# A change to a kernel

A Trainium2 kernel in raw Bass. Each change is traced through the code before it is run; then its result is given, and at the end why.

## The inputs

From the reference program:

~~~python
D_MODEL = 1024
BATCH = 1
SEQ = 512
DEPTH = 2
MLA_HEADS = 8
MLA_Q_LORA = 256
MLA_KV_LORA = 128
MLA_NOPE = 64
MLA_ROPE = 32
MLA_V = 64
DIFF_HEADS = 8
DIFF_HEAD_DIM = 32
DIFF_ROT = DIFF_HEAD_DIM // 4
DIFF_QK = DIFF_HEADS * 2 * DIFF_HEAD_DIM
DIFF_V = DIFF_HEADS * 2 * DIFF_HEAD_DIM
SSM_GROUP = 16
SSM_GROUPS = 32
SSM_WIDTH = SSM_GROUP * SSM_GROUPS
SSM_STATE = 64
N_BRANCH = 3
IN_WIDTH = MLA_Q_LORA + MLA_KV_LORA + MLA_ROPE + 2 * DIFF_QK + DIFF_V + SSM_WIDTH + N_BRANCH * D_MODEL
ROPE_THETA = 500000.0
Q_BLOCK = 128
N_EXPERTS = 32
N_GROUPS = 8
EXPERTS_PER_GROUP = N_EXPERTS // N_GROUPS
TOP_K = 2
EXPERT_FF = 512
MOE_BLOCK = 128
DN_ALPHA = (2 * DEPTH) ** 0.25
DN_BETA = (8 * DEPTH) ** -0.25
LN_EPS = 1e-5
RMS_EPS = 1e-6
kernel_name = "hybrid_mla_diff_s5_moe_deepnorm"
~~~

The reference program's inputs, by name, type and shape:

~~~text
x: float32 [1, 512, 1024]
positions: int32 [1, 512]
w_in: float32 [2, 1024, 5536]
b_gate: float32 [2, 3, 1024]
mla_q_norm: float32 [2, 256]
mla_w_uq: float32 [2, 256, 768]
mla_kv_norm: float32 [2, 128]
mla_w_ukv: float32 [2, 128, 1024]
mla_w_out: float32 [2, 512, 1024]
diff_lambda: float32 [2, 4, 32]
diff_subln: float32 [2, 64]
diff_w_out: float32 [2, 512, 1024]
ssm_a_re: float32 [2, 32, 64]
ssm_a_im: float32 [2, 32, 64]
ssm_log_dt: float32 [2, 32]
ssm_b_re: float32 [2, 32, 64, 16]
ssm_b_im: float32 [2, 32, 64, 16]
ssm_c_re: float32 [2, 32, 16, 64]
ssm_c_im: float32 [2, 32, 16, 64]
ssm_d: float32 [2, 512]
ssm_w_glu: float32 [2, 512, 2048]
w_o: float32 [2, 1024, 1024]
ln_gain: float32 [2, 2, 1024]
ln_bias: float32 [2, 2, 1024]
router_w: float32 [1024, 32]
router_bias: float32 [32]
moe_w_gate: float32 [2, 32, 1024, 512]
moe_w_up: float32 [2, 32, 1024, 512]
moe_w_down: float32 [2, 32, 512, 1024]
~~~

## The kernel

This version passes the check below. Parts that the changes do not touch are left out, as marked.

~~~python
import math
from contextlib import ExitStack
import numpy as np
import concourse.bass as bass
from concourse import mybir
F32 = mybir.dt.float32
I32 = mybir.dt.int32
U32 = mybir.dt.uint32
ALU = mybir.AluOpType
ACT = mybir.ActivationFunctionType
AXX = mybir.AxisListType.X
P = 128
BANK = 512
DEPTH = 2
SEQ = 512
D_MODEL = 1024
TT = SEQ // P
KD = D_MODEL // P
Q_LORA, KV_LORA, ROPE_A, NOPE, V_DIM = 256, 128, 32, 64, 64
HEADS = 8
# ... lines 21 to 25 left out
OFF_SSM = OFF_DIFF + 3 * DIFF_COLS
SSM_W, GROUP, GROUPS, STATES = 512, 16, 32, 64
OFF_GATE = OFF_SSM + SSM_W
STILES = GROUPS * STATES // P
FINE = 32
COARSE = SEQ // FINE
DOUBLINGS = 10
EXPERTS, EGROUPS, EPER, FF = 32, 8, 4, 512
# ... lines 34 to 39 stand in the diff
THETA = 500000.0
NEG = -1e30
# ... lines 42 to 77 left out
def layer_table():
    li = np.array([0.8 - 0.6 * math.exp(-0.3 * l) for l in range(DEPTH)])
# ... lines 80 to 86 stand in the diff
    lora_ready=(1, 0, 0, 0, 0, 0),
    q_ready=(0, 2, 0, 0, 0, 0), kv_ready=(0, 2, 0, 0, 0, 0), diff_copied=(0, 2, 0, 0, 0, 0),
    diff_ready=(0, 2, 0, 0, 0, 0), max_ready=(0, 6, 0, 0, 0, 0), mix_ready=(0, 8, 0, 0, 0, 0),
    oa_ready=(0, 2, 0, 0, 0, 0), pads_ready=(0, 1, 0, 0, 0, 0), rot_ready=(0, 4, 0, 0, 0, 0),
    scan_ready=(0, 4, 0, 0, 0, 0), h_ready=(0, 4, 0, 0, 0, 0),
# ... lines 92 to 97 stand in the diff
for _b in range(7):
    RAISED[f"full{_b}"] = RAISED[f"b{_b}"]
    RAISED[f"free{_b}"] = RAISED[f"b{_b}"]
RAISED["free7"] = RAISED["b7"]
def at(name, phase, n, step=0):
    v = n
    for k, (ph, steps) in enumerate(STEPS.items()):
        if ph == phase:
            return v + step * RAISED[name][k]
        v += steps * RAISED[name][k]
class Chain:
    def __init__(self, eng, sem):
        self.eng, self.sem, self.n = eng, sem, 0
    def reset(self):
        self.eng.sem_clear(self.sem)
        self.n = 0
    def add(self, ins):
        ins.then_inc(self.sem, 1)
        self.n += 1
        return ins
    def wait(self):
        if self.n:
            self.eng.wait_ge(self.sem, self.n)
    def then(self, ins):
        self.add(ins)
        self.wait()
def build(nc, t_in, consts, layer_consts, out):
    ctx = ExitStack()
    sb = ctx.enter_context(nc.sbuf_tensor("sb", [P, 53100], F32))
    psum = ctx.enter_context(nc.psum_tensor("psum", [P, 8, BANK], F32))
    pos_i = ctx.enter_context(nc.sbuf_tensor("pos_i", [P, TT], I32))
    row_x = [ctx.enter_context(nc.sbuf_tensor(f"row_x{i}", [P, 1], U32)) for i in range(2)]
    row_y = [ctx.enter_context(nc.sbuf_tensor(f"row_y{i}", [P, 1], U32)) for i in range(2)]
    row_none = ctx.enter_context(nc.sbuf_tensor("row_none", [P, 1], U32))
# ... lines 132 to 137 stand in the diff
            self.at, self.end = start, end
        def take(self, *dims):
            n = int(np.prod(dims))
            v = sb[:, self.at:self.at + n]
            self.at += n
            assert self.at <= self.end, (self.at, self.end)
            if len(dims) > 1:
                names = "abcd"[:len(dims)]
                spec = " ".join(names)
                v = v.rearrange(f"p ({spec}) -> p {spec}", **dict(zip(names, dims)))
            return v
# ... lines 149 to 152 left out
    ident, ones = const("ident"), const("ones")
    xT = kept.take(KD, SEQ)
    uT = kept.take(4, SEQ)
    yT = kept.take(4, SEQ)
    x_at = kept.at
# ... lines 158 to 170 left out
    a1 = Area(base, 53100)
    wd = a1.take(2, KD, 3 * P)
# ... lines 173 to 178 stand in the diff
    radius, phi = a1.take(STILES), a1.take(STILES)
    bbar = a1.take(2, STILES, GROUP)
    c_nat = a1.take(2, 4, STATES)
# ... lines 182 to 198 left out
    a3 = Area(heads_at, 53100)
    q_h, k_h, v_h = a3.take(TT, 96), a3.take(TT, 96), a3.take(TT, 64)
# ... lines 201 to 207 stand in the diff
    soft = a3.take(12, TT)
    pads = Area(x_at + 2048, x_at + 4096).take(4, 512)
    bT, cT = a3.take(2, 512), a3.take(2, 4, 32)
# ... lines 211 to 228 stand in the diff
    a6 = Area(base, 53100)
    e_down = [a6.take(KF, D_MODEL) for _ in range(2)]
    xg = [a6.take(D_MODEL) for _ in range(2)]
# ... lines 232 to 252 left out
    def sem(name):
        sems[name] = ctx.enter_context(nc.semaphore(name))
        return sems[name]
    setup_in = sem("setup_in")
    setup_ang = sem("setup_ang")
    setup_trig = sem("setup_trig")
    setup_zero = sem("setup_zero")
    layer_first = sem("layer_first").num
    full = [sem(f"full{b}") for b in range(8)]
    free = [sem(f"free{b}") for b in range(8)]
    L = {n: sem(n) for n in RAISED if n[0:4] not in ("full", "free") and not (n[0] == "b" and n[1:].isdigit())}
# ... lines 264 to 272 stand in the diff
    score_ready, pick_ready, slots_ready, xmid_ready = (sem(n) for n in ("score_ready", "pick_ready", "slots_ready", "xmid_ready"))
    layer_last = sem("layer_last").num
    pass_first = sem("pass_first").num
    STAGES = ("idx", "x0", "x1", "gate", "up", "h", "y0", "y1")
    efull = {b: sem(f"efull_{b}") for b in STAGES}
    efree = {b: sem(f"efree_{b}") for b in STAGES}
    ebank = {b: k for k, b in enumerate(STAGES)}
    sel_ready, he_ready, silu_ready, rows_ready = sem("sel_ready"), sem("he_ready"), sem("silu_ready"), sem("rows_ready")
    eg_in, eu_in, ed_in = ([sem(f"{n}_in{i}") for i in range(2)] for n in ("eg", "eu", "ed"))
    pass_last = sem("pass_last").num
    gathered = [sem(f"gathered{i}") for i in range(2)]
    scattered = [sem(f"scattered{i}") for i in range(2)]
    arr = {n: sem(f"arrive_{n}") for n in ("layer", "moe", "pass", "passed", "end")}
    go = {n: sem(f"go_{n}") for n in ("layer", "moe", "pass", "passed", "end")}
    tick = sem("tick")
    chains = {n: sem(f"chain_{n}") for n in ("pe", "act", "dve", "pool")}
    out_done = sem("out_done")
# ... lines 290 to 293 left out
    def host(sp, name, clears, start=True):
# ... lines 295 to 300 left out
    def claim(pe, b, phase, u, step=0):
        v = at(f"free{b}", phase, u, step)
        if not (isinstance(v, int) and v == 0):
            pe.wait_ge(free[b], v)
    def filled(eng, b, phase, u, step=0):
        eng.wait_ge(full[b], at(f"full{b}", phase, u + 1, step))
# ... lines 307 to 312 stand in the diff
    S3 = lambda v, *shape: v.to_broadcast(list(shape))
    ctx.enter_context(nc.allow_non_contiguous_dma(reason="small parameters, a number for each partition"))
    block = ctx.enter_context(nc.Block())
    @block.sync
    def _(sp):
        sp.dma_start(cst, consts).then_inc(setup_in, 16)
        sp.dma_start(x_tok, tok3(x_d[0])).then_inc(setup_in, 16)
        sp.dma_start(pos_i[:], t_in["positions"].rearrange("a (t p) -> p (a t)", p=P)).then_inc(setup_in, 16)
        sp.dma_start(router_w, rows(t_in["router_w"])).then_inc(setup_in, 16)
        sp.dma_start(router_b, bcast(t_in["router_bias"])).then_inc(setup_in, 16)
        sp.wait_ge(setup_in, 80)
        with sp.Fori(0, DEPTH) as l:
            host(sp, "layer", [range(layer_first, layer_last + 1), go["moe"], go["end"]])
            wl = w_in[l]
# ... lines 327 to 342 left out
            sp.dma_start(w_ssm, rows(wl[:, OFF_SSM:OFF_SSM + SSM_W])).then_inc(wssm_in, 16)
            for dst, src in loads:
                sp.dma_start(dst, src).then_inc(small_in, 16)
            sp.dma_start(w_mla, rows(wl[:, 0:MLA_COLS])).then_inc(wmla_in, 16)
            sp.dma_start(uq, rows(t_in["mla_w_uq"][l])).then_inc(wuq_in, 16)
# ... lines 348 to 384 stand in the diff
            filled(sp, 5, "merge", 1, 1)
            sp.wait_ge(L["merged_ready"], at("merged_ready", "merge", 12, 1))
            sp.dma_start(ln_g, bcast(t_in["ln_gain"][l][0])).then_inc(ln_in, 16)
            sp.dma_start(ln_b, bcast(t_in["ln_bias"][l][0])).then_inc(ln_in, 16)
            sp.dma_start(ln2_g, bcast(t_in["ln_gain"][l][1])).then_inc(ln2_in, 16)
            sp.dma_start(ln2_b, bcast(t_in["ln_bias"][l][1])).then_inc(ln2_in, 16)
            def expert_loads(w, names, q):
                for i in range(2):
                    sp.dma_start(w[i], rows(t_in[names[0]][l][2 * q + i])).then_inc(names[1][i], 16)
# ... lines 394 to 399 left out
            sp.dma_start(tok3(x_mid), x_tok).then_inc(xmid_ready, 16)
# ... lines 401 to 403 left out
            with sp.Fori(0, PASSES) as ps:
                with sp.If(most_chosen > ps * SLOTS):
# ... lines 406 to 409 left out
                    with sp.Fori(1, PAIRS) as q:
                        sp.wait_ge(efull["gate"], q)
# ... lines 412 to 429 left out
    def _(pe):
        ch = Chain(pe, chains["pe"])
        pe.wait_ge(setup_in, 80)
        with pe.Fori(0, DEPTH) as l:
# ... lines 434 to 442 left out
            for c in range(4):
# ... lines 444 to 448 left out
                mm.then_inc(full[c], 1)
            pe.wait_ge(wmla_in, 16)
            for t in range(TT):
                for k in range(KD):
                    mm = pe.matmul(psum[:, 4 + t, 0:MLA_COLS], xT[:, k, t * P:(t + 1) * P], w_mla[:, k, :], start=(k == 0), stop=(k == KD - 1))
                mm.then_inc(full[4 + t], 1)
            pe.wait_ge(L["lora_ready"], 1)
            for j in range(3):
# ... lines 457 to 459 left out
                mm.then_inc(full[j], 1)
# ... lines 461 to 463 left out
            with pe.Fori(0, 4) as c:
                par_w = c % 2
                pe.wait_ge(L["pads_ready"], at("pads_ready", "heads", 1, c))
                for i in range(4):
                    claim(pe, 6, "heads", i, c)
                    for j in range(4):
                        mm = pe.transpose(psum[:, 6, j * P:(j + 1) * P], pads[:, i, j * P:(j + 1) * P], ident)
                    mm.then_inc(full[6], 1)
                for hh in range(2):
                    h = 2 * c + hh
                    u4, u5, u6, us = 7 * hh, 7 * hh, 4 + 8 * hh, 3 * hh
                    claim(pe, 4, "heads", u4, c)
                    for t in range(TT):
                        for k in range(2):
                            mm = pe.matmul(psum[:, 4, t * 96:(t + 1) * 96], loraT[:, k, t * P:(t + 1) * P],
                                           uq[:, k, bass.ds(h * 96, 96)], start=(k == 0), stop=(k == 1))
                    mm.then_inc(full[4], 1)
# ... lines 481 to 484 left out
                    mm.then_inc(full[5], 1)
                    if hh == 0:
                        pe.wait_ge(L["wd_ready"], at("wd_ready", "heads", 1, c))
                    for i, b in enumerate((6, 4)):
# ... lines 489 to 494 left out
                        mm.then_inc(full[b], 1)
                    pe.wait_ge(L["q_ready"], at("q_ready", "heads", hh + 1, c))
# ... lines 497 to 499 left out
                    mm.then_inc(full[5], 1)
                    pe.wait_ge(L["kv_ready"], at("kv_ready", "heads", hh + 1, c))
# ... lines 502 to 504 left out
                    mm.then_inc(full[6], 1)
                    def scores(q, k, u):
                        for t in range(TT):
# ... lines 508 to 527 stand in the diff
                    emptied(pe, 6, "heads", u6 + 1, c)
                    scores(qT[0:96, :], kT[0:96, :], 0)
                    pe.wait_ge(L["diff_ready"], at("diff_ready", "heads", hh + 1, c))
                    for i, b, u in ((0, 4, u4 + 2), (1, 5, u5 + 2)):
# ... lines 532 to 535 left out
                        mm.then_inc(full[b], 1)
                    for j in range(2):
                        for i in range(2):
                            claim(pe, 6, "heads", u6 + 2 + 2 * j + i, c)
                            if hh == 0 and j == 0 and i == 0:
                                emptied(pe, 6, "heads", 3, c)
# ... lines 542 to 552 stand in the diff
                        pe.wait_ge(L["h_ready"], at("h_ready", "heads", tile + 1, c))
                        if tile == 0:
                            claim(pe, 7, "heads", 0, c)
                        for i in range(2):
                            mm = pe.matmul(psum[32 * tile:32 * tile + 32, 7, :], cT[:, i, tile, :], hst[:, tile % 2, i, :],
# ... lines 558 to 563 stand in the diff
                pe.wait_ge(L["oa_ready"], at("oa_ready", "heads", 2, c))
                claim(pe, 4, "heads", 14, c)
                for t in range(TT):
                    mm = pe.transpose(psum[:, 4, t * P:(t + 1) * P], oa_tok[:, t, :], ident)
                mm.then_inc(full[4], 1)
            for i in range(4):
                claim(pe, i, "join", 0)
                for t in range(TT):
                    pe.wait_ge(L["ob_ready"], at("ob_ready", "join", t + 1))
                    mm = pe.transpose(psum[:, i, t * P:(t + 1) * P], ob_tok[:, t, 2 * i:2 * i + 2, :].rearrange("p a b -> p (a b)"), ident)
                mm.then_inc(full[i], 1)
            for i in range(4):
                emptied(pe, i, "join", 0)
# ... lines 577 to 595 stand in the diff
                            for k in range(4):
                                mm = pe.matmul(psum[:, 4 + b, :], src[:, k, tok], wy[3][:, k, :], start=(k == 0), stop=(k == 3))
                            mm.then_inc(full[4 + b], 1)
# ... lines 599 to 601 left out
                        mm.then_inc(full[2 + b], 1)
            for k in range(KD):
                claim(pe, k, "tail", 0)
                for t in range(TT):
                    pe.wait_ge(L["merged_ready"], at("merged_ready", "merge", 9 + t, 1))
                    mm = pe.transpose(psum[:, k, t * P:(t + 1) * P], merged[:, t, k * P:(k + 1) * P], ident)
                mm.then_inc(full[k], 1)
            for k in range(KD):
                emptied(pe, k, "tail", 0)
            pe.wait_ge(wo_in, 16)
            for t in range(TT):
                for n in range(2):
# ... lines 614 to 616 left out
                    mm.then_inc(full[b], 1)
            for k in range(KD):
# ... lines 619 to 622 left out
                mm.then_inc(full[k], 1)
# ... lines 624 to 637 left out
            with pe.Fori(0, PASSES) as ps:
                with pe.If(most_chosen > ps * SLOTS):
# ... lines 640 to 656 left out
                    def product(stage, lhs, chunks, w, cols):
                        for k in range(chunks):
                            for i in range(2):
                                half = slice(i * SLOTS, (i + 1) * SLOTS)
# ... lines 661 to 694 left out
    def _(act):
        ch = Chain(act, chains["act"])
        copy = lambda o, i: act.copy(o, i)
# ... lines 698 to 700 left out
        with act.Fori(0, DEPTH) as l:
# ... lines 702 to 729 left out
            for j in range(3):
                filled(act, j, "front", 2)
                copy(loraT[:, j, :], psum[:, j, :]).then_inc(free[j], 1)
            with act.Fori(0, 4) as c:
                ch.reset()
                for i in range(2):
                    filled(act, 6, "heads", i, c)
                    copy(bT[:, i, :], psum[:, 6, :]).then_inc(free[6], 1)
                for i in range(2):
                    filled(act, 6, "heads", 2 + i, c)
                    for j in range(4):
                        ins = copy(cT[:, i, j, :], psum[:, 6, j * 160:j * 160 + 32])
                        if j < 3:
                            ch.add(ins)
                    ins.then_inc(free[6], 1)
                for hh in range(2):
                    u4, u5, u6, us = 7 * hh, 7 * hh, 4 + 8 * hh, 3 * hh
                    filled(act, 5, "heads", u5, c)
                    kv = psum[:, 5, :].rearrange("p (t n) -> p t n", t=TT)
                    if hh == 0:
                        act.wait_ge(krope_ready, 1)
                    ch.add(copy(k_h[:, :, 0:NOPE], kv[:, :, 0:NOPE]))
                    ch.add(copy(k_h[:, :, NOPE:96], krope))
                    copy(v_h, kv[:, :, NOPE:P]).then_inc(free[5], 1)
                    act.drain().then_inc(L["kv_ready"], 1)
                    for i, b in enumerate((6, 4)):
                        filled(act, b, "heads", (u6, u4 + 1)[i], c)
                        copy(d_h[:, 2 * i:2 * i + 2, :], psum[:, b, 0:384].rearrange("p (t n) -> p t n", t=2)).then_inc(free[b], 1)
                    act.drain().then_inc(L["diff_copied"], 1)
                    filled(act, 5, "heads", u5 + 1, c)
                    copy(qT[0:96, :], psum[0:96, 5, :]).then_inc(free[5], 1)
                    filled(act, 4, "heads", u4 + 2, c)
                    copy(dqT[0:64, :], psum[0:64, 4, :]).then_inc(free[4], 1)
                    def take_bu(j):
                        tile = 2 * hh + j
                        for i in range(2):
                            filled(act, 6, "heads", u6 + 2 + 2 * j + i, c)
                            copy(bu[:, tile % 2, i, :], psum[:, 6, :]).then_inc(free[6], 1)
# ... lines 768 to 785 stand in the diff
                filled(act, 4, "heads", 14, c)
                act.wait_ge(x_saved, 16)
                copy(oaT[:, bass.ds(c, 1), :].rearrange("p a n -> p (a n)"), psum[:, 4, :]).then_inc(free[4], 1)
            ch.reset()
            act.wait_ge(L["rms_mean"], at("rms_mean", "join", 1))
            act.activation(ms_b, ms_b, ACT.Sqrt).then_inc(L["rms_root"], 1)
# ... lines 792 to 809 stand in the diff
                    act.activation(st[:, t, 14:15], st[:, t, 13:14], ACT.Sqrt).then_inc(L["ln_root"], 1)
            for k in range(0, KD, 2):
                filled(act, k, "tail", 0)
                copy(xT[:, k, :], psum[:, k, :]).then_inc(free[k], 1)
            roots(ln_st, "tail")
            for k in range(0, KD, 2):
                filled(act, k, "tail", 2)
                copy(xT[:, k, :], psum[:, k, :]).then_inc(free[k], 1)
            filled(act, 0, "tail", 3)
            act.activation(sc, psum[:, 0, 0:TT * EXPERTS].rearrange("p (t e) -> p t e", t=TT), ACT.Sigmoid).then_inc(free[0], 1)
            meet(act, "moe")
            most_chosen = act.value_load(most[0:1, 0:1], min_val=0, max_val=SEQ)
            with act.Fori(0, PASSES) as ps:
                with act.If(most_chosen > ps * SLOTS):
                    meet(act, "pass")
                    def take_x(q):
                        act.wait_ge(efull["x0"], q + 1)
                        copy(xgT[:, 0:4, :].rearrange("p a b -> p (a b)"), psum[:, ebank["x0"], :]).then_inc(efree["x0"], 1)
                    take_x(0)
                    with act.Fori(0, PAIRS // 2) as two:
                        for par in range(2):
                            q = two * 2 + par
                            act.wait_ge(efull["gate"], q + 1)
                            act.wait_ge(efree["up"], q + 1)
                            act.activation(silu, psum[:, ebank["gate"], :], ACT.Silu).then_inc(efree["gate"], 1)
                            take_x(q + 1)
                            act.wait_ge(efull["h"], q + 1)
                            copy(hT.rearrange("p a b -> p (a b)"), psum[:, ebank["h"], :]).then_inc(efree["h"], 1)
# ... lines 838 to 845 left out
    def _(v):
        ch = Chain(v, chains["dve"])
        tt, ts, stt = v.tensor_tensor, v.tensor_scalar, v.scalar_tensor_tensor
# ... lines 849 to 853 left out
        ch.then(stt(out=rope_ang[:, 0], in0=rope_ang[:, 1], scalar=-PI_HI, in1=rope_ang[:, 0], op0=ALU.mult, op1=ALU.add))
        ch.then(stt(out=rope_ang[:, 0], in0=rope_ang[:, 1], scalar=-PI_LO, in1=rope_ang[:, 0], op0=ALU.mult, op1=ALU.add))
# ... lines 856 to 866 left out
        with v.Fori(0, DEPTH) as l:
# ... lines 868 to 898 left out
            ch.add(tt(krope[:, :, 0:16], rtmp[:, 0, :, 0:16], rtmp[:, 1, :, 16:32], ALU.subtract))
            ch.then(tt(krope[:, :, 16:32], rtmp[:, 0, :, 16:32], rtmp[:, 1, :, 0:16], ALU.add))
            v.sem_inc(krope_ready, 1)
            with v.Fori(0, 4) as c:
                ch.reset()
                for hh in range(2):
                    u4, u5, u6, us = 7 * hh, 7 * hh, 4 + 8 * hh, 3 * hh
                    filled(v, 4, "heads", u4, c)
                    q = psum[:, 4, 0:384].rearrange("p (t n) -> p t n", t=TT)
                    t0, t1 = (tmp_h[:, i].rearrange("p (t n) -> p t n", t=TT) for i in range(2))
                    ch.add(v.tensor_copy(q_h[:, :, 0:NOPE], q[:, :, 0:NOPE]))
                    ch.add(tt(t0, q[:, :, NOPE:96], cc_a.rearrange("p t a b -> p t (a b)"), ALU.mult))
# ... lines 911 to 915 left out
                    v.wait_ge(L["diff_copied"], at("diff_copied", "heads", hh + 1, c))
# ... lines 917 to 936 left out
                    def scans(j):
                        tile = 2 * hh + j
                        v.wait_ge(L["rot_ready"], at("rot_ready", "heads", tile + 1, c))
                        emptied(v, 6, "heads", u6 + 3 + 2 * j, c)
# ... lines 941 to 955 stand in the diff
                    filled(v, 5, "heads", u5 + 2, c)
# ... lines 957 to 968 left out
                    emptied(v, 3, "heads", us + 2, c)
                    ch.then(v.reciprocal(soft[:, 9:11, :], soft[:, 4:6, :]))
# ... lines 971 to 982 stand in the diff
                    ch.then(v.tensor_copy(tmp_o, o))
                    v.sem_inc(free[6], 1)
# ... lines 985 to 1005 left out
            with v.Fori(0, 2) as n:
                ch.reset()
                for i in range(3):
# ... lines 1009 to 1025 stand in the diff
                x = x_tok[:, t, :]
                for i in range(2):
# ... lines 1028 to 1039 left out
            for k in range(1, KD, 2):
                filled(v, k, "tail", 0)
                v.tensor_copy(xT[:, k, :], psum[:, k, :]).then_inc(free[k], 1)
# ... lines 1043 to 1051 left out
            for k in range(1, KD, 2):
                filled(v, k, "tail", 2)
                v.tensor_copy(xT[:, k, :], psum[:, k, :]).then_inc(free[k], 1)
# ... lines 1055 to 1110 left out
            with v.Fori(0, PASSES) as ps:
                with v.If(most_chosen > ps * SLOTS):
# ... lines 1113 to 1116 left out
                    def take_rows(q, par, column, rows_to):
                        for i in range(2):
                            half, at_ = slice(i * SLOTS, (i + 1) * SLOTS), 8 * par + 2 * i + column
# ... lines 1120 to 1163 left out
    def _(g):
        ch = Chain(g, chains["pool"])
        tt, ts = g.tensor_tensor, g.tensor_scalar
        g.wait_ge(setup_in, 80)
        ch.then(ts(row_none[:], const("tok")[:, 0:1], FAR, None, ALU.add))
        with g.Fori(0, DEPTH) as l:
# ... lines 1170 to 1240 left out
            with g.Fori(0, 4) as c:
# ... lines 1242 to 1255 left out
                def back(tile):
                    g.wait_ge(L["scan_ready"], at("scan_ready", "heads", tile + 1, c))
                    cos, sin, gr, gi = rot[:, tile % 2, 0], rot[:, tile % 2, 1], gsc[:, 0], gsc[:, 1]
# ... lines 1259 to 1276 left out
                g.sem_inc(L["pads_ready"], 1)
# ... lines 1278 to 1344 left out
~~~

## The check

Each version is built for the chip and then run in the instruction-level simulator with its race detector on. The run must end, and the outputs must be finite and agree with the reference within bounds. A version can fail by a data race, a semaphore race, a deadlock, NaN or inf, wrong values, a read of memory that it has not written, or a refusal by the build. The simulator fills memory that was never written with NaN and refuses most reads of bytes that still belong to an earlier tile.

## Change 1, to the kernel above

~~~diff
--- before.py
+++ after.py
@@ -34,6 +34,7 @@
 KF = FF // P
 SLOTS = P // 2
 PASSES = SEQ // SLOTS
+GATE_W = 3 * D_MODEL // HEADS
 PAIRS = EXPERTS // 2
 ALPHA = (2 * DEPTH) ** 0.25
 LN_EPS, RMS_EPS, SUB_EPS = 1e-5, 1e-6, 1e-5
@@ -80,7 +81,7 @@
     return np.broadcast_to(np.stack([li, 1.0 - li], 1)[:, None, :], (DEPTH, P, 2)).astype(np.float32).copy()
 STEPS = dict(front=1, heads=4, join=1, merge=2, tail=1, last=1)
 RAISED = dict(
-    b0=(3, 6, 1, 6, 4, 0), b1=(3, 6, 1, 6, 4, 0), b2=(3, 6, 1, 6, 3, 0), b3=(2, 6, 1, 6, 3, 0),
+    b0=(3, 6, 1, 0, 4, 0), b1=(3, 6, 1, 0, 4, 0), b2=(3, 6, 1, 6, 3, 0), b3=(2, 6, 1, 6, 3, 0),
     b4=(2, 15, 0, 2, 3, 0), b5=(2, 14, 0, 2, 3, 0), b6=(2, 20, 0, 0, 3, 0), full7=(2, 0, 0, 0, 3, 0),
     b7=(2, 1, 0, 0, 3, 0),
     sq_sums=(1, 0, 0, 0, 0, 0), rms_mean=(1, 0, 1, 0, 0, 0), rms_root=(1, 0, 1, 0, 0, 0),
@@ -92,6 +93,7 @@
     h_used=(0, 4, 0, 0, 0, 0), wd_ready=(0, 1, 0, 0, 0, 0),
     ob_ready=(0, 0, 4, 0, 0, 0), gelu_done=(0, 0, 1, 0, 0, 0),
     y_ready=(0, 1, 0, 0, 0, 0), g_used=(0, 4, 0, 0, 0, 0),
+    gate_full=(0, 8, 0, 0, 0, 0), gate_taken=(0, 8, 0, 0, 0, 0), gate_room=(2, 8, 0, 0, 0, 0),
     merged_ready=(0, 0, 0, 12, 0, 0),
     ln_var=(0, 0, 0, 0, 4, 4), ln_root=(0, 0, 0, 0, 4, 4), ln_ready=(0, 0, 0, 0, 4, 4),
 )
@@ -132,6 +134,7 @@
     most = ctx.enter_context(nc.sbuf_tensor("most", [P, 1], I32))
     x_old = nc.dram_tensor("x_old", [SEQ, D_MODEL], F32, kind="Internal").ap()
     x_mid = nc.dram_tensor("x_mid", [SEQ, D_MODEL], F32, kind="Internal").ap()
+    gates_d = nc.dram_tensor("gates_d", [SEQ, 3 * D_MODEL], F32, kind="Internal").ap()
     y_moe = nc.dram_tensor("y_moe", [2 * SEQ, D_MODEL], F32, kind="Internal").ap()
     class Area:
         def __init__(self, start, end):
@@ -173,6 +176,7 @@
     uq, ukv = a1.take(2, HEADS * 96), a1.take(HEADS * 128)
     loraT = a1.take(3, SEQ)
     krope = a1.take(TT, ROPE_A)
+    norms_at = a1.at
     qn_bc, kvn_bc, subln = a1.take(Q_LORA), a1.take(KV_LORA), a1.take(2 * HD)
     lam_in = a1.take(4, HD)
     a_re, a_im, dt_, inv_a = (a1.take(STILES) for _ in range(4))
@@ -201,7 +205,13 @@
     qT, kT = a3.take(SEQ), a3.take(SEQ)
     d_h = a3.take(TT, 3 * 64)
     dqT, dkT = a3.take(SEQ), a3.take(SEQ)
-    p1, p2, pT = a3.take(TT, SEQ), a3.take(TT, SEQ), a3.take(TT, SEQ)
+    p1, p2, pT = (a3.take(P * TT * (TT + 1) // 2) for _ in range(3))
+    def causal_part(p, t, a=0, b=None):
+        start = P * t * (t + 1) // 2
+        return p[:, start + a:start + (b if b else (t + 1) * P)]
+    gw = a3.take(KD, GATE_W)
+    gb = Area(norms_at, norms_at + Q_LORA + KV_LORA).take(GATE_W)
+    gout = a3.take(2, GATE_W)
     oa_tok = a3.take(TT, P)
     tmp_h = a3.take(4, TT * 32)
     tmp_o = a3.take(TT, 64)
@@ -211,18 +221,17 @@
     rot = a3.take(2, 2, SEQ)
     rtm = a3.take(2, SEQ)
     bu = a3.take(2, 2, SEQ)
-    xab, xrot = a3.take(2, SEQ), a3.take(2, SEQ)
+    xab = a3.take(2, SEQ)
     gsc = a3.take(2, SEQ)
     hst = a3.take(2, 2, SEQ)
     a4 = Area(base, 53100)
     merged = a4.take(TT, D_MODEL)
     w_o = a4.take(KD, D_MODEL)
     m_at = a4.at
-    wg = [a4.take(KD, BANK) for _ in range(3)]
+    gates = a4.take(TT, 3 * D_MODEL)
     wy = [a4.take(4, BANK) for _ in range(4)]
-    sg = a4.take(4, BANK)
+    sg = a4.take(2, BANK)
     mtmp = a4.take(BANK)
-    bias_g = Area(x_at - 4096, x_at).take(3, BANK)
     a5 = Area(a4.at, 53100)
     ln_g, ln_b = a5.take(D_MODEL), a5.take(D_MODEL)
     ln_st, ln2_st = a5.take(TT, 16), a5.take(TT, 16)
@@ -264,9 +273,9 @@
     small_in, wssm_in, wmla_in, wuq_in = sem("small_in"), sem("wssm_in"), sem("wmla_in"), sem("wuq_in")
     wd_in = [sem(f"wd_in{i}") for i in range(2)]
     x_saved, wo_in, x_back, ln_in, ln2_in, y_in_s = (sem(n) for n in ("x_saved", "wo_in", "x_back", "ln_in", "ln2_in", "y_in_s"))
-    wg_in = [sem(f"wg_in{i}") for i in range(3)]
+    gw_in, gates_saved = sem("gw_in"), sem("gates_saved")
+    gates_in = [sem(f"gates_in{i}") for i in range(3)]
     wy_in = [sem(f"wy_in{i}") for i in range(4)]
-    bg_in = sem("bg_in")
     dt_ready, lam_ready, lam_exp, ang_ready, trig_ready, inv_ready, coef_ready = (
         sem(n) for n in ("dt_ready", "lam_ready", "lam_exp", "ang_ready", "trig_ready", "inv_ready", "coef_ready"))
     krope_ready, subln_ready = sem("krope_ready"), sem("subln_ready")
@@ -307,6 +316,7 @@
     def emptied(eng, b, phase, u, step=0):
         eng.wait_ge(free[b], at(f"free{b}", phase, u + 1, step))
     x_d, w_in = t_in["x"], t_in["w_in"]
+    b_gate_flat = t_in["b_gate"].rearrange("l a b -> l (a b)")
     tok3 = lambda d: d.rearrange("(t p) d -> p t d", p=P)
     rows = lambda d: d.rearrange("(k p) n -> p k n", p=P)
     bcast = lambda d: d.partition_broadcast(P)
@@ -348,37 +358,54 @@
             sp.dma_start(ukv, t_in["mla_w_ukv"][l]).then_inc(wuq_in, 16)
             sp.dma_start(tok3(x_old), x_tok).then_inc(x_saved, 16)
             diff_w = wl[:, OFF_DIFF:OFF_SSM].rearrange("(k p) (s c n) -> c s p k n", p=P, s=3, n=P)
+            def load_diff(c, par):
+                for i in range(3):
+                    sp.dma_start(wd[:, par, :, i * P:(i + 1) * P], diff_w[c, i]).then_inc(wd_in[par], 16)
+            def load_gate(b):
+                sp.dma_start(gw, rows(wl[:, bass.ds(b * GATE_W + OFF_GATE, GATE_W)])).then_inc(gw_in, 16)
+                sp.dma_start(gb[0:1, :], b_gate_flat[bass.ds(l, 1), bass.ds(b * GATE_W, GATE_W)]).then_inc(gw_in, 16)
+            def serve_heads(c, par, last):
+                sp.wait_ge(wd_in[par], 48 * (c // 2 + 1))
+                sp.sem_inc(L["wd_ready"], 1)
+                for hh in range(2):
+                    for t in range(TT):
+                        sp.wait_ge(L["gate_taken"], at("gate_taken", "heads", 4 * hh + t + 1, c))
+                        sp.dma_start(gates_d[t * P:(t + 1) * P, bass.ds(c * 2 * GATE_W + hh * GATE_W, GATE_W)], gout[:, t % 2, :]).then_inc(gates_saved, 16)
+                        if hh == 1 and t == 0 and not last:
+                            load_diff(c + 2, par)
+                        if t == TT - 1 and not (last and par == 1 and hh == 1):
+                            load_gate(2 * c + hh + 1)
+                        sp.wait_ge(gates_saved, c * 128 + 16 * (4 * hh + t + 1))
+                        sp.sem_inc(L["gate_room"], 1)
+            for c in range(2):
+                load_diff(c, c)
+            sp.wait_ge(L["pads_ready"], at("pads_ready", "heads", 1))
+            sp.wait_ge(krope_ready, 1)
+            load_gate(0)
+            for _i in range(2):
+                sp.sem_inc(L["gate_room"], 1)
             for c in range(4):
-                srcs = [diff_w[c, s] for s in range(3)]
-                if c >= 2:
-                    sp.wait_ge(wd_in[c % 2], 48)
-                    sp.sem_inc(L["wd_ready"], 1)
-                    filled(sp, 4, "heads", 8, c - 2)
-                for s in range(3):
-                    sp.dma_start(wd[:, c % 2, :, s * P:(s + 1) * P], srcs[s]).then_inc(wd_in[c % 2], 16)
-            for c in (2, 3):
-                sp.wait_ge(wd_in[c % 2], 96)
-                sp.sem_inc(L["wd_ready"], 1)
+                serve_heads(c, c % 2, c >= 2)
+            def load_branch(i, n):
+                w2 = [rows(t_in["mla_w_out"][l]), rows(t_in["diff_w_out"][l]), rows(t_in["ssm_w_glu"][l])][i]
+                if n:
+                    filled(sp, 3, "merge", 2 * i + 1, 0)
+                sp.dma_start(wy[i], w2[:, :, n * BANK:(n + 1) * BANK]).then_inc(wy_in[i], 16)
+                if i == 2:
+                    sp.dma_start(wy[3], w2[:, :, D_MODEL + n * BANK:D_MODEL + (n + 1) * BANK]).then_inc(wy_in[3], 16)
             sp.wait_ge(L["gelu_done"], at("gelu_done", "join", 1))
             for b in range(4):
                 emptied(sp, b, "join", 0)
-            for n in range(2):
-                half = slice(n * BANK, (n + 1) * BANK)
-                for i in range(3):
-                    if n:
-                        filled(sp, 1, "merge", 2 * i + 1, 0)
-                        filled(sp, 3, "merge", 2 * i + 1, 0)
-                    col = OFF_GATE + i * D_MODEL + n * BANK
-                    sp.dma_start(wg[i], rows(wl[:, col:col + BANK])).then_inc(wg_in[i], 16)
-                    sp.dma_start(bias_g[0:1, i, :], t_in["b_gate"][l][i:i + 1, half]).then_inc(bg_in, 16)
-                    w2 = [rows(t_in["mla_w_out"][l]), rows(t_in["diff_w_out"][l]), rows(t_in["ssm_w_glu"][l])][i]
-                    sp.dma_start(wy[i], w2[:, :, half]).then_inc(wy_in[i], 16)
-                    if i == 2:
-                        if n:
-                            filled(sp, 5, "merge", 1, 0)
-                        sp.dma_start(wy[3], w2[:, :, D_MODEL + n * BANK:D_MODEL + (n + 1) * BANK]).then_inc(wy_in[3], 16)
-                if n == 0:
-                    sp.dma_start(w_o, rows(t_in["w_o"][l])).then_inc(wo_in, 16)
+            for i in range(3):
+                col = slice(i * D_MODEL, (i + 1) * D_MODEL)
+                if i == 0:
+                    load_branch(0, 0)
+                sp.dma_start(gates[:, :, col], tok3(gates_d[:, col])).then_inc(gates_in[i], 16)
+                if i:
+                    load_branch(i, 0)
+            sp.dma_start(w_o, rows(t_in["w_o"][l])).then_inc(wo_in, 16)
+            for i in range(3):
+                load_branch(i, 1)
             filled(sp, 3, "merge", 5, 1)
             sp.wait_ge(x_saved, 16)
             sp.dma_start(x_tok, tok3(x_old)).then_inc(x_back, 16)
@@ -508,20 +535,29 @@
                             claim(pe, t, "heads", us + u, c)
                             pe.matmul(psum[:, t, 0:(t + 1) * P], q[:, t * P:(t + 1) * P], k[:, 0:(t + 1) * P],
                                       start=True, stop=True).then_inc(full[t], 1)
+                    def gate_tile(t):
+                        if t == 0:
+                            pe.wait_ge(gw_in, h * 32 + 32)
+                        if hh or t:
+                            pe.wait_ge(L["gate_taken"], at("gate_taken", "heads", 4 * hh + t, c))
+                        dst = psum[:, 0, P:P + GATE_W]
+                        for k in range(KD):
+                            pe.matmul(dst, xT[:, k, t * P:(t + 1) * P], gw[:, k, :], start=(k == 0), stop=False)
+                        pe.matmul(dst, ones[0:1, :], gb[0:1, :], start=False, stop=True).then_inc(L["gate_full"], 1)
                     def attend(p, v, first4, first5, last6, ready):
                         for t in range(TT):
                             b, u = (4, first4 + t // 2) if t % 2 == 0 else (5, first5 + t // 2)
                             ready(t)
                             claim(pe, b, "heads", u, c)
                             for kb in range(t + 1):
-                                mm = pe.transpose(psum[:, b, kb * P:(kb + 1) * P], p[:, t, kb * P:(kb + 1) * P], ident)
+                                mm = pe.transpose(psum[:, b, kb * P:(kb + 1) * P], causal_part(p, t, kb * P, (kb + 1) * P), ident)
                             mm.then_inc(full[b], 1)
                         claim(pe, 6, "heads", last6, c)
                         for t in range(TT):
                             b, u = (4, first4 + t // 2) if t % 2 == 0 else (5, first5 + t // 2)
                             emptied(pe, b, "heads", u, c)
                             for kb in range(t + 1):
-                                mm = pe.matmul(psum[:, 6, t * 64:(t + 1) * 64], pT[:, t, kb * P:(kb + 1) * P], v(kb),
+                                mm = pe.matmul(psum[:, 6, t * 64:(t + 1) * 64], causal_part(pT, t, kb * P, (kb + 1) * P), v(kb),
                                                start=(kb == 0), stop=(kb == t))
                         mm.then_inc(full[6], 1)
                     emptied(pe, 5, "heads", u5 + 1, c)
@@ -542,11 +578,13 @@
                             tile = 2 * hh + j
                             pe.matmul(psum[:, 6, :], bT[:, i, tile * P:(tile + 1) * P], uT[:, bass.ds(c, 1), :].rearrange("p a n -> p (a n)"),
                                       start=True, stop=True).then_inc(full[6], 1)
+                    gate_tile(0)
                     attend(p1, lambda kb: v_h[:, kb, :], u4 + 3, u5 + 3, u6 + 6,
                            lambda t: emptied(pe, t, "heads", us, c))
                     emptied(pe, 4, "heads", u4 + 2, c)
                     emptied(pe, 5, "heads", u5 + 2, c)
                     scores(dqT[0:32, :], dkT[0:32, :], 1)
+                    gate_tile(1)
                     scores(dqT[32:64, :], dkT[32:64, :], 2)
                     def c_products(j):
                         tile = 2 * hh + j
@@ -558,6 +596,8 @@
                                            start=(i == 0), stop=(i == 1))
                         mm.then_inc(L["h_used"], 1)
                     c_products(0)
+                    gate_tile(2)
+                    gate_tile(3)
                     attend(p1, lambda kb: d_h[:, kb, 128:192], u4 + 5, u5 + 5, u6 + 7,
                            lambda t: pe.wait_ge(L["mix_ready"], at("mix_ready", "heads", 4 * hh + t + 1, c)))
                     c_products(1)
@@ -577,19 +617,13 @@
             emptied(pe, 4, "heads", 14, 3)
             pe.wait_ge(L["gelu_done"], at("gelu_done", "join", 1))
             with pe.Fori(0, 2) as n:
-                pe.wait_ge(bg_in, n * 48 + 48)
                 for i in range(3):
-                    pe.wait_ge(wg_in[i], n * 16 + 16)
                     pe.wait_ge(wy_in[i], n * 16 + 16)
                     if i == 2:
                         pe.wait_ge(wy_in[3], n * 16 + 16)
                     for t in range(TT):
                         tok = slice(t * P, (t + 1) * P)
                         b, u = t % 2, 2 * i + t // 2
-                        claim(pe, b, "merge", u, n)
-                        for k in range(KD):
-                            pe.matmul(psum[:, b, :], xT[:, k, tok], wg[i][:, k, :], start=(k == 0), stop=False)
-                        pe.matmul(psum[:, b, :], ones[0:1, :], bias_g[0:1, i, :], start=False, stop=True).then_inc(full[b], 1)
                         src = (oaT, obT, yT)[i]
                         if i == 2:
                             claim(pe, 4 + b, "merge", t // 2, n)
@@ -768,18 +802,26 @@
                     def exps(n, p, scale):
                         act.wait_ge(L["max_ready"], at("max_ready", "heads", us + n + 1, c))
                         for t in range(TT):
-                            act.activation(p[:, t, 0:(t + 1) * P], psum[:, t, 0:(t + 1) * P], ACT.Exp, bias=soft[:, n, t:t + 1],
+                            act.activation(causal_part(p, t), psum[:, t, 0:(t + 1) * P], ACT.Exp, bias=soft[:, n, t:t + 1],
                                            scale=scale, accum_out=soft[:, 3 + n, t:t + 1]).then_inc(free[t], 1)
                     def take_p(b, u, t):
                         filled(act, b, "heads", u, c)
-                        copy(pT[:, t, 0:(t + 1) * P], psum[:, b, 0:(t + 1) * P]).then_inc(free[b], 1)
+                        copy(causal_part(pT, t), psum[:, b, 0:(t + 1) * P]).then_inc(free[b], 1)
+                    def take_gate(t):
+                        act.wait_ge(L["gate_full"], at("gate_full", "heads", 4 * hh + t + 1, c))
+                        act.wait_ge(L["gate_room"], at("gate_room", "heads", 4 * hh + t - 1, c))
+                        act.activation(gout[:, t % 2, :], psum[:, 0, P:P + GATE_W], ACT.Sigmoid).then_inc(L["gate_taken"], 1)
                     take_bu(0)
                     exps(0, p1, SCALE_A)
                     take_bu(1)
+                    take_gate(0)
                     for t in range(TT):
                         take_p(4 + t % 2, 7 * hh + 3 + t // 2, t)
                     exps(1, p1, SCALE_B)
+                    take_gate(1)
                     exps(2, p2, SCALE_B)
+                    take_gate(2)
+                    take_gate(3)
                     filled(act, 6, "heads", u6 + 6, c)
                     for t in (1, 3):
                         take_p(5, u5 + 5 + t // 2, t)
@@ -792,18 +834,11 @@
             act.wait_ge(L["y_ready"], at("y_ready", "join", 0))
             act.activation(yT, yT, ACT.Gelu_apprx_tanh).then_inc(L["gelu_done"], 1)
             with act.Fori(0, 2) as n:
-                for i in range(3):
-                    for t in range(TT):
-                        b, u = t % 2, 2 * i + t // 2
-                        g = 4 * i + t
-                        filled(act, b, "merge", u, n)
-                        if g >= 2:
-                            act.wait_ge(L["merged_ready"], at("merged_ready", "merge", g - 1, n))
-                        act.activation(sg[:, b, :], psum[:, b, :], ACT.Sigmoid).then_inc(free[b], 1)
-                        if i == 2:
-                            filled(act, 4 + b, "merge", t // 2, n)
-                            act.activation(sg[:, 2 + b, :], psum[:, 4 + b, :], ACT.Sigmoid).then_inc(free[4 + b], 1)
-                act.wait_ge(L["merged_ready"], at("merged_ready", "merge", 12, n))
+                for t in range(TT):
+                    b = t % 2
+                    filled(act, 4 + b, "merge", t // 2, n)
+                    act.wait_ge(L["merged_ready"], at("merged_ready", "merge", 7 + t, n))
+                    act.activation(sg[:, b, :], psum[:, 4 + b, :], ACT.Sigmoid).then_inc(free[4 + b], 1)
             def roots(st, phase):
                 for t in range(TT):
                     act.wait_ge(L["ln_var"], at("ln_var", phase, t + 1))
@@ -941,15 +976,15 @@
                         cos, sin, br, bi = rot[:, tile % 2, 0], rot[:, tile % 2, 1], bu[:, tile % 2, 0], bu[:, tile % 2, 1]
                         ch.add(tt(xab[:, 0], br, cos, ALU.mult))
                         ch.then(tt(xab[:, 1], bi, sin, ALU.mult))
-                        ch.then(tt(xrot[:, 0], xab[:, 0], xab[:, 1], ALU.add))
-                        ch.add(tt(xab[:, 0], bi, cos, ALU.mult))
-                        ch.then(tt(xab[:, 1], br, sin, ALU.mult))
-                        ch.then(tt(xrot[:, 1], xab[:, 0], xab[:, 1], ALU.subtract))
+                        ch.add(tt(xab[:, 0], xab[:, 0], xab[:, 1], ALU.add))
+                        ch.add(tt(bi, bi, cos, ALU.mult))
+                        ch.then(tt(br, br, sin, ALU.mult))
+                        ch.then(tt(bi, bi, br, ALU.subtract))
                         if tile > 0:
                             v.wait_ge(L["g_used"], at("g_used", "heads", tile, c))
                         r = S3(radius[:, bass.ds(4 * c + tile, 1)], P, SEQ)
                         for i in range(2):
-                            ch.add(v.tensor_tensor_scan(gsc[:, i, :], r, xrot[:, i, :], 0.0, ALU.mult, ALU.add))
+                            ch.add(v.tensor_tensor_scan(gsc[:, i, :], r, (xab[:, 0], bi)[i], 0.0, ALU.mult, ALU.add))
                         ch.wait()
                         v.sem_inc(L["scan_ready"], 1)
                     maxima(0, SCALE_A)
@@ -971,12 +1006,12 @@
                     ch.then(ts(soft[:, 11, :], soft[:, 10, :], lam[:, 0:1], None, ALU.mult))
                     for t in range(TT):
                         w = (t + 1) * P
-                        ch.then(ts(p2[:, t, 0:w], p2[:, t, 0:w], soft[:, 11, t:t + 1], None, ALU.mult))
-                        ch.then(stt(out=p1[:, t, 0:w], in0=p1[:, t, 0:w], scalar=soft[:, 9, t:t + 1], in1=p2[:, t, 0:w], op0=ALU.mult, op1=ALU.subtract))
+                        ch.then(ts(causal_part(p2, t), causal_part(p2, t), soft[:, 11, t:t + 1], None, ALU.mult))
+                        ch.then(stt(out=causal_part(p1, t), in0=causal_part(p1, t), scalar=soft[:, 9, t:t + 1], in1=causal_part(p2, t), op0=ALU.mult, op1=ALU.subtract))
                         v.sem_inc(L["mix_ready"], 1)
                     for t in (0, 2):
                         filled(v, 4, "heads", u4 + 5 + t // 2, c)
-                        v.tensor_copy(pT[:, t, 0:(t + 1) * P], psum[:, 4, 0:(t + 1) * P]).then_inc(free[4], 1)
+                        v.tensor_copy(causal_part(pT, t), psum[:, 4, 0:(t + 1) * P]).then_inc(free[4], 1)
                     filled(v, 6, "heads", u6 + 7, c)
                     o = psum[:, 6, 0:256].rearrange("p (t n) -> p t n", t=TT)
                     ob = ob_tok[:, :, bass.ds(2 * c + hh, 1), :].rearrange("p t a n -> p t (a n)")
@@ -1009,17 +1044,22 @@
                     for t in range(TT):
                         b, u = t % 2, 2 * i + t // 2
                         m = merged[:, t, bass.ds(n * BANK, BANK)]
-                        emptied(v, b, "merge", u, n)
+                        gate = gates[:, t, bass.ds(n * BANK + i * D_MODEL, BANK)]
+                        if t == 0:
+                            v.wait_ge(gates_in[i], 16)
                         filled(v, 2 + b, "merge", u, n)
                         if i == 0:
-                            tt(m, sg[:, b, :], psum[:, 2 + b, :], ALU.mult).then_inc(free[2 + b], 1)
-                            v.wait_ge(free[2 + b], at(f"free{2 + b}", "merge", u + 1, n))
+                            ch.then(tt(m, gate, psum[:, 2 + b, :], ALU.mult))
+                            v.sem_inc(free[2 + b], 1)
+                        elif i == 1:
+                            ch.then(tt(mtmp, gate, psum[:, 2 + b, :], ALU.mult))
+                            v.sem_inc(free[2 + b], 1)
+                            ch.then(tt(m, m, mtmp, ALU.add))
                         else:
+                            emptied(v, 4 + b, "merge", t // 2, n)
                             ch.then(tt(mtmp, sg[:, b, :], psum[:, 2 + b, :], ALU.mult))
                             v.sem_inc(free[2 + b], 1)
-                            if i == 2:
-                                emptied(v, 4 + b, "merge", t // 2, n)
-                                ch.then(tt(mtmp, mtmp, sg[:, 2 + b, :], ALU.mult))
+                            ch.then(tt(mtmp, mtmp, gate, ALU.mult))
                             ch.then(tt(m, m, mtmp, ALU.add))
                         v.sem_inc(L["merged_ready"], 1)
             def layernorm(st, g, b, t, phase):
~~~

### Trace

1. Hunks in order.
- `GATE_W = 3*1024//8 = 384`.
- `RAISED`: b0 and b1 merge counts go from 6 to 0. New: `gate_full` and `gate_taken` (8 per heads trip), `gate_room` (2, then 8 per trip).
- New DRAM tensor `gates_d` [512, 3072]; `norms_at` marks `qn_bc`.
- `p1`, `p2`, `pT` are packed to 1280 words through `causal_part`; new `gw`, `gout`, and `gb` laid over `qn_bc`/`kvn_bc`.
- `xrot` removed; `wg` becomes `gates`; `sg` has 2 slots; `bias_g` removed.
- Semaphores `gw_in`, `gates_saved`, `gates_in` replace `wg_in`, `bg_in`; new view `b_gate_flat`.
- SP: `load_diff`, `load_gate`, `serve_heads`, `load_branch`, reload of `gates`.
- PE: `gate_tile` writes `psum[:, 0, P:P + GATE_W]`, four calls per head; merge gate matmuls removed.
- ACT: `take_gate`; the merge loop keeps only banks 4 and 5.
- DVE: rotation in place on `bu` and `xab`; packed p; the merge reads `gates`.

2. Sizes. `gb` needs 384 words and its area is 256+128 = 384. `causal_part` starts at 0, 128, 384, 768 and ends at 768+512 = 1280, the size taken. Area a3 loses 3·768+1024 = 3328 words and gains 3072+768 = 3840, net +512 words; `heads_at` is left out, so the total cannot be formed. In a4, `gates` (12288 words) takes the place and size of `wg`, and `sg` shrinks. The gate output is columns 128 to 511 of bank 0, inside one bank.

3. `gw` and `gb`. The first load follows waits on `pads_ready` and `krope_ready`. The readers of `qn_bc`, `kvn_bc` and the earlier owners of the `gw` bytes are in lines left out. PE waits `gw_in >= h*32+32`: 32 at h=0, 160 at h=4, 256 at h=7. Loads are block 0 plus seven more, the last one skipped by `last and par == 1 and hh == 1`, so 8·32 = 256. Can a reload overtake the matmuls? `load_gate(h+1)` follows `gate_taken >= 8c+4hh+4`, raised by the sigmoid that waited on `gate_full` for t=3. The Trainium skill, "TensorE: Matmul & The Clock Gate", states that matmuls end in program order, so all readers of `gw` are done.

4. `gout` slots. With g = 8c+4hh+t, `take_gate` waits `gate_room >= 2+g-1 = g+1`. The count is 2 plus the completed saves, so g−1 saves are complete, which includes gate g−2, the former holder of slot `t % 2`. For g=2 the wait is 3 (save 0 done); for g=31 it is 32 (save 29 done). SP waits `gates_saved >= 16(g+1)` before the next store, so only one store is in flight. The reload of `gates` comes after the wait for 512.

5. `wd`. `load_diff(c+2, par)` follows `gate_taken >= 8c+5`, hence `gate_tile(0)` of hh=1, which PE issues after that head's projection matmuls at lines 488 to 495 (their operands are left out). `wd_in[par]` is awaited at 48, 48, 96, 96, matching three DMAs per load.

6. Bank 0, `gate_tile(0)`. Bank 0 also holds the scores of t=0 in columns 0 to 127. Does the gate write meet the read by `exps(0)`? The claim before it, `claim(pe, 6, "heads", u6+5, c)`, waits for the first copy of `take_bu(1)`, which ACT queues after `exps(0)`. No wait on `free[0]` is made; the order rests on ACT's FIFO queue alone. This place is doubtful but not decisive. The written bits are safe: each score is a single `start=True, stop=True` matmul, and no other PE write to bank 0 falls inside a gate group.

7. Bank 0, `gate_tile(1)`, trip c=0, hh=0. PE issues `scores(dqT[0:32, :], dkT[0:32, :], 1)`, raising `full[0]` to `full[3]`, then `gate_tile(1)`. Its only wait is `gate_taken >= at(..., 4*hh+t, c) = 1`, raised by `take_gate(0)`, which precedes the `take_p` copies that `attend` has already awaited. Nine matmuls then write bank 0, columns 128 to 511, on all 128 partitions. On ACT, `exps(1, p1, SCALE_B)` waits only `max_ready >= 2` and reads `psum[:, 0, 0:128]`. The wait on `gate_full >= 2` sits in `take_gate(1)`, after `exps(1)`. The body of `maxima` is left out. The next PE increment after the gate group is `full[0]` of `scores(..., 2)`, whose `claim(pe, 0, "heads", us+2, c)` itself waits for `free[0]` from `exps(1)`, so no later full count can order `exps(1)` behind the gate. The Trainium skill, "PSUM — Partial Sum Buffer", states that two engines in one bank and quadrant collide even at disjoint columns, and that guards must go by bank, not by address. PE's write and ACT's read of bank 0 are unordered.

8. The same question for the later calls. `scores(..., 2)` at t=0 is released by `free[0]` from the first activation of `exps(1)` and writes columns 0 to 127, while ACT goes on to `take_gate(1)` and reads `psum[:, 0, P:P + GATE_W]`; `gate_taken` is not awaited by `scores`. `gate_tile(2)` waits `gate_taken >= 2`, raised by `take_gate(1)`, and the next ACT instruction group is `exps(2)`, reading bank 0. Both pairs lack an ordering wait and recur for all eight heads. `gate_tile(3)` waits `gate_taken >= 3`, raised after `exps(2)` in ACT's queue.

9. In-place rotation. `tt(bi, bi, cos)` and `tt(br, br, sin)` come after the `ch.then` that waited for the first two products, and the subtraction follows another `ch.then`, giving bi·cos − br·sin as before. ACT rewrites a `bu` slot two tiles later, behind `full[6]`. PE raises that after `c_products`, which waits `h_ready`; GpSimd's `back` waits `scan_ready`, raised after `ch.wait()`. The line raising `h_ready` is left out.

10. Merge. The removed `filled(sp, 5, "merge", 1, 0)` is covered by `filled(sp, 3, "merge", 5, 0)`: at i=2, t=3 the `wy[3]` matmuls precede the one raising `full[3]`. ACT writes `sg[:, b]` after `merged_ready >= 12n+7+t`; at t=2 this is 9, so merge step 8, the reader of slot 0, is finished; at n=1, t=0 it is 19, above the 11 needed. Steps 0 to 7 need nothing from ACT, so no cycle forms. DVE waits `gates_in[i] >= 16` before its first read. The zero counts for b0 and b1 agree with the removed claims and fills.

11. Weighing. Counts, slots and values close on the printed lines, and no deadlock appears. The a3 limit and the owners of `gb` and `gw` cannot be checked. The fault that the printed lines show is the sharing of bank 0: `gate_tile(1)` against `exps(1)` in the first head of layer 0, then the two pairs of step 8. A detector that went by bytes alone would see disjoint columns and could let the version pass. The check counts bank conflicts as data races, so the forecast is a data race on bank 0.

Verdict before the run: it fails with a data race (chance of passing: 13 in 100).

### Result

The version failed with a data race.

~~~text
PsumBankConflict: PSUM bank conflict (core 0): DVE READ(psum) and the earlier PE WRITE(psum) both use PSUM bank 0, partitions 0-31, and nothing orders them: the earlier instruction is PE instruction #232 and engine DVE is only synchronized with PE instructions through #222.
Prior Instruction I-1064 :  PE Matmult out=[dt.float32@psum_set+128:[[4096, 128], [1, 384]]] in=[dt.float32@sb_set+39363:[[53100, 128], [1, 384]], dt.float32@sb_set+3928:[[53100, 128], [1, 128]]] start_tensor_calc=False stop_tensor_calc=False tile_size=(128, 128) tile_position=(0, 0) 
Current Instruction I-2971 : DVE TensorTensor wait:S[full0]>=R[DVE_tmp_2968] out=[dt.float32@psum_set:[[4096, 128], [1, 128]]] in=[dt.float32@psum_set:[[4096, 128], [1, 128]], dt.float32@sb_set+448:[[53100, 128], [1, 128]]] op=AluOpType.add  update:S[chain_dve]++1
~~~

## Trying a fix

The fault lies at step 7's site, but the message names another pair. The prior instruction is PE #232, a 384-column gate matmul writing bank 0 from column 128. The current one is a DVE add on columns 0 to 127 of bank 0, waiting on `full0`, likely the mask add in the left-out `maxima`. DVE is synchronized only through PE #222. `scores(..., 1)` raises `full[0]`, and the added `gate_tile(1)` then writes bank 0 without waiting for DVE or for `exps(1)`. A repair can start each gate tile after the `exps` activation that empties bank 0, which follows `max_ready` and so DVE's use, and hold `scores(..., 2)` until `take_gate(1)` has read. Waiting inside `gate_tile` covers all four calls, step 8's included; the other banks carry their own sequences.

~~~diff
--- before.py
+++ after.py
@@ -541,4 +541,5 @@
                         if hh or t:
                             pe.wait_ge(L["gate_taken"], at("gate_taken", "heads", 4 * hh + t, c))
+                        emptied(pe, 0, "heads", us + min(t, 2), c)
                         dst = psum[:, 0, P:P + GATE_W]
                         for k in range(KD):
@@ -586,4 +587,5 @@
                     scores(dqT[0:32, :], dkT[0:32, :], 1)
                     gate_tile(1)
+                    pe.wait_ge(L["gate_taken"], at("gate_taken", "heads", 4 * hh + 2, c))
                     scores(dqT[32:64, :], dkT[32:64, :], 2)
                     def c_products(j):
~~~

The waits on `free[0]` ask for score uses `us`, `us + 1`, `us + 2` and again `us + 2`, so each gate group follows DVE's and ACT's use. The new `gate_taken` wait ends the gate read before the next scores; the other score rounds follow copies that ACT queues after its gate reads. No awaited activation needs the held PE work, so no cycle appears. The left-out owners of `gw` and `gb` could still hide a second race, which keeps the chance moderate. Chance of passing: 75 in 100.

The patched version passed the check.

The run confirms that the added waits remove the conflict and that no deadlock appears; the patched version was not run on a chip. The patch cures the fault. It gives up overlap: `scores(..., 2)` now waits for `take_gate(1)`. The waits at t=0 and t=3 repeat order already present, and neither edit was tested alone. The try guessed at the left-out `maxima`. It also states `gate_tile(1)` as fact, though the message names no call.

## Why change 1 failed

The rule is in the Trainium skill, "PSUM — Partial Sum Buffer": two engines in one bank and quadrant collide even at disjoint columns, so guards go by bank. Before the change, the printed PE writes to bank 0 in this loop stood behind `claim`. The message's distance of ten also fits `gate_tile(2)`, where the two matmuls of `c_products(0)` come between. By that page a chip would be harmed: overlap raises `PSUM_COLLISION` and gives wrong data (not run).

The trace in hindsight. Step 7 decided it: `gate_tile(1)` writes bank 0 with only `gate_taken` awaited, and disjoint columns do not protect. It named ACT's `exps(1)` as the reader. That pair is also unordered on the printed lines (not run), but the message reports DVE first; step 7 noted that `maxima` was left out. In the patched version both pairs of step 8 are ordered: the first by the `gate_taken` wait after `gate_tile(1)`, the second by the wait on `free[0]` inside `gate_tile`. Steps 2, 3, 5 and 9 rested on left-out lines. The patched version changes no layout line and keeps `gw` and `gb`, and it passed, so the a3 limit holds and the check found no fault in those owners. Step 11's doubt about a byte-level detector is settled: it goes by bank.

To carry over. When a new matmul output is placed in unused columns of a PSUM bank that another engine reads or writes, check that it is ordered, before or after, against every access by another engine to the same bank and quadrant. Semaphores that order only the write and the read of the new columns do not by themselves give that order.
